# A change to a kernel

A Trainium2 kernel in Tile for eight cores. Each change is traced through the code before it is run; then its result is given, and at the end why.

## The inputs

From the reference program:

~~~python
D_MODEL = 1024
BATCH = 1
SEQ = 1024
DEPTH = 2
MIX_WIDTH = D_MODEL
CONV_CH = MIX_WIDTH // 2
CONV_WIDTH = 31
SG_CH = MIX_WIDTH - CONV_CH
SG_HEADS = 4
SG_HEAD_DIM = SG_CH // SG_HEADS
SG_CHUNK = 128
IN_AB = 2 * CONV_CH + 2 * SG_CH
DIFF_HEAD_DIM = 64
DIFF_HEADS = D_MODEL // (2 * DIFF_HEAD_DIM)
Q_BLOCK = 128
N_BUCKETS = 32
MAX_DISTANCE = 128
D_FF = 4 * D_MODEL
N_EVEN = (DEPTH + 1) // 2
N_ODD = DEPTH // 2
RMS_EPS = 1e-6
LN_EPS = 1e-5
SUBLN_EPS = 1e-5
kernel_name = "hybrid_conv_gmlp_diffattn_adaln_encoder"
_drawn_inputs = setup_float32
def setup_float32(seed: int = 0) -> dict:
    key = jax.random.key(0)
    ks = iter(jax.random.split(key, 40))
    nrm = lambda shape, s: jax.random.normal(next(ks), shape, jnp.float32) * s
    gain = lambda shape: 1.0 + nrm(shape, 0.02)
    D = D_MODEL
    return {
        "x": nrm((BATCH, SEQ, D), 1.0),
        "c": nrm((BATCH, D), 1.0),
        "mix_norm_g": gain((DEPTH, D)),
        "mix_mod_w": nrm((DEPTH, D, 3 * D), 0.5 * D ** -0.5),
        "mix_mod_b": nrm((DEPTH, 3 * D), 0.02),
        "ab_w_in": nrm((N_EVEN, D, IN_AB), D ** -0.5),
        "conv_w": nrm((N_EVEN, CONV_WIDTH, CONV_CH), CONV_WIDTH ** -0.5),
        "conv_b": nrm((N_EVEN, CONV_CH), 0.02),
        "conv_ln_g": gain((N_EVEN, CONV_CH)),
        "conv_ln_b": nrm((N_EVEN, CONV_CH), 0.02),
        "sg_ln_g": gain((N_EVEN, SG_CH)),
        "sg_ln_b": nrm((N_EVEN, SG_CH), 0.02),
        "sg_w": nrm((N_EVEN, SG_HEADS, SG_CHUNK, SG_CHUNK), SG_CHUNK ** -0.5),
        "sg_b": nrm((N_EVEN, SG_HEADS, SG_CHUNK), 0.02),
        "ab_w_out": nrm((N_EVEN, MIX_WIDTH, D), MIX_WIDTH ** -0.5),
        "attn_w_qkv": nrm((N_ODD, D, 3 * D), D ** -0.5),
        "lam_q1": nrm((N_ODD, DIFF_HEAD_DIM), 0.1),
        "lam_k1": nrm((N_ODD, DIFF_HEAD_DIM), 0.1),
        "lam_q2": nrm((N_ODD, DIFF_HEAD_DIM), 0.1),
        "lam_k2": nrm((N_ODD, DIFF_HEAD_DIM), 0.1),
        "subln_g": gain((N_ODD, 2 * DIFF_HEAD_DIM)),
        "attn_w_out": nrm((N_ODD, D, D), D ** -0.5),
        "rel_bias_table": nrm((N_BUCKETS, DIFF_HEADS), 0.2),
        "mlp_norm_g": gain((DEPTH, D)),
        "mlp_mod_w": nrm((DEPTH, D, 3 * D), 0.5 * D ** -0.5),
        "mlp_mod_b": nrm((DEPTH, 3 * D), 0.02),
        "mlp_w1": nrm((DEPTH, D, D_FF), D ** -0.5),
        "mlp_w2": nrm((DEPTH, D_FF, D), D_FF ** -0.5),
        "final_norm_g": gain((D,)),
    }
def setup_float32(seed=0):
    import zlib
    import numpy as np
    out = dict(_drawn_inputs(seed))
    spreads = {}
    factors = {'mix_norm_g': 8.0,
     'conv_b': 64.0,
     'conv_ln_g': 64.0,
     'conv_ln_b': 64.0,
     'sg_ln_g': 8.0,
     'sg_ln_b': 8.0,
     'sg_b': 8.0,
     'lam_q1': 3.654,
     'lam_q2': 5.672,
     'lam_k2': 4.53,
     'subln_g': 64.0,
     'rel_bias_table': 28.517,
     'mlp_norm_g': 4.735,
     'final_norm_g': 7.55}
    for name, (base, spread) in spreads.items():
        noise = np.random.default_rng([zlib.crc32(name.encode()), seed]).standard_normal(out[name].shape)
        drawn = base * np.exp(spread * noise) if base else spread * noise
        out[name] = __import__('jax').numpy.asarray(drawn.astype(out[name].dtype))
    for name, factor in factors.items():
        out[name] = (out[name] * factor).astype(out[name].dtype)
    return out
def setup_inputs():
    return {k: jnp.asarray(v).astype(jnp.bfloat16) for k, v in setup_float32(0).items()}
~~~

## The kernel

This version passes the check below. Parts that the changes do not touch are left out, as marked.

~~~python
import math
import ml_dtypes
import numpy as np
import concourse.bass as bass
from concourse import mybir
from concourse.replica_groups import get_hbm_peer
G = [list(range(8))]
BF = mybir.dt.bfloat16
F16 = mybir.dt.float16
F32 = mybir.dt.float32
ALU = mybir.AluOpType
AF = mybir.ActivationFunctionType
ALL8 = ("core_a", "core_b", "hbm")
LAMBDA_INIT = 0.8 - 0.6 * math.exp(-0.3)
BUCKET_STARTS = [0, 1, 2, 3, 4, 5, 6, 7, 8, 12, 16, 23, 32, 46, 64, 91]
def input_shard_spec():
    return {
        "mix_mod_w": (None, None, ALL8),
        "mlp_mod_w": (None, None, ALL8),
        "mix_mod_b": (None, ALL8),
        "mlp_mod_b": (None, ALL8),
        "mlp_w1": (None, None, "hbm"),
        "mlp_w2": (None, "hbm", None),
        "rel_bias_table": (None, ALL8),
    }
def bucket_onehot():
    rel = np.arange(2048) - 1023
    b = np.searchsorted(np.array(BUCKET_STARTS), np.abs(rel), side="right") - 1
    b = b + np.where(rel > 0, 16, 0)
    return (b[None, :] == np.arange(32)[:, None]).astype(ml_dtypes.bfloat16)
def halo_mask():
    m = np.ones((8, 128, 2), np.float32)
    m[0, :, 0] = 0.0
    m[7, :, 1] = 0.0
    return m
def kernel(tc, ins, outs):
    nc = tc.nc
    out = outs[0]
    pid = nc.partition_id()
    prev_id = (pid + 7) % 8
    next_id = (pid + 1) % 8
    ident_d = nc.inline_tensor(np.eye(128).astype(ml_dtypes.bfloat16), name="c_ident")
    onehot_d = nc.inline_tensor(bucket_onehot(), name="c_onehot")
    mask_d = nc.inline_tensor(halo_mask(), name="c_halomask")
    def pair_exchange(dst, src, _n=[0]):
        _n[0] += 1
        with tc.collective(replica_groups=G, shared_outs=[dst], sems=1, stream=f"px{_n[0]}") as cc:
            (recv,) = cc.sems
            n = 0
            for arm in tc.SwitchCoreId([mybir.EngineType.Pool], n=128):
                peer = get_hbm_peer(arm.pa)
                n = bin(peer.peer_dma_mask).count("1")
                cc.remote_dma(
                    dst, src, remote_sem=recv, pid=peer.peer_pid,
                    routing_id=peer.peer_routing_id, dma_engine_mask=peer.peer_dma_mask,
                )
            cc.wait_inc(recv, n, acquire=[dst])
    def allgather(dst, src, pattern="R p f -> S p R f"):
        with tc.collective(replica_groups=G, shared_outs=[dst], sems=1) as cc:
            (recv,) = cc.sems
            inc = cc.remote_dma_broadcast_einops(dst, src, remote_sem=recv, repeat=pattern)
            cc.wait_inc(recv, inc, acquire=[dst])
    with tc.sbuf_pool(name="main", bufs=1) as pool, tc.sbuf_pool(name="wk", bufs=2) as wk, \
            tc.tile_pool(name="dr", bufs=1, space=bass.MemoryType.DRAM) as dpool:
        mx_guard = tc.sbuf_pool(name="mx", bufs=1)
        mx = mx_guard.__enter__()
        def after(inst, other):
            tc.add_manual_dep(inst.ins, other.ins.name, mybir.DependencyInfo(
                mybir.DependencyClass.Sync, mybir.DependencyReason.DATA), reason="load order")
        def order(inst, other):
            tc.add_manual_dep(inst.ins, other.ins.name, mybir.DependencyInfo(
                mybir.DependencyClass.NoSync, mybir.DependencyReason.DATA), reason="engine order")
        queue = []
        def load(dst, src):
            half = dst.shape[1] // 2
            for h in range(2):
                c = slice(h * half, (h + 1) * half)
                i = nc.sync.dma_start(out=dst[:, c], in_=src[:, c])
                if len(queue) >= 3:
                    after(i, queue[-3])
                queue.append(i)
            return i
        cT = pool.tile([128, 8], BF, name="cT")
        nc.scalar.dma_start(out=cT[:], in_=ins["c"][0, :].rearrange("(p k) -> p k", k=8))
        ident = pool.tile([128, 128], BF, name="ident")
# ... lines 86 to 88 left out
        def load_mod(s, key, l):
            t = wk.tile([128, 8, 384], BF, name="modw", tag="modw", bufs=2)
            i = load(t[:], ins[key + "_mod_w"][l].rearrange("(p k) n -> p k n", k=8))
            modw[s] = t
            return i
        load_mod(0, "mix", 0)
        modb_t = {}
        for key in ("mix", "mlp"):
            t = pool.tile([1, 768], BF, name=f"modb_{key}")
# ... lines 98 to 101 left out
        vecA = mx.tile([16, 128], BF, name="vecA")
        nc.scalar.dma_start(out=vecA[:], in_=ins["mix_norm_g"].rearrange("l (k p) -> (l k) p", p=128))
        convw = mx.tile([124, 128], BF, name="convw")
        nc.scalar.dma_start(out=convw[:], in_=ins["conv_w"][0].rearrange("t (b c) -> (t b) c", c=128))
        x_own = mx.tile([128, 1024], BF, name="x_own")
        nc.sync.dma_start(out=x_own[:], in_=ins["x"][0, bass.ds(pid * 128, 128), :])
        x_halo = mx.tile([32, 1024], BF, name="x_halo")
        nc.sync.dma_start(out=x_halo[0:16, :], in_=ins["x"][0, bass.ds(prev_id * 128 + 112, 16), :])
        nc.sync.dma_start(out=x_halo[16:32, :], in_=ins["x"][0, bass.ds(next_id * 128, 16), :])
        def chunk(name, a, b):
            return wk.tile([128, a, b], BF, name=name, tag="wb", bufs=12)
        w_in = {}
        w_in_v = ins["ab_w_in"][0].rearrange("(k p) n -> p k n", p=128)
        def load_in(c):
            w_in[c] = chunk(f"w_in{c}", 8, 512)
            return load(w_in[c][:], w_in_v[:, :, c * 512:(c + 1) * 512])
# ... lines 118 to 121 left out
        mask = pool.tile([128, 2], F32, name="mask")
        nc.sync.dma_start(out=mask[:], in_=mask_d[bass.ds(pid, 1), :, :].rearrange("o p t -> p (o t)"))
        convb = mx.tile([1, 512], BF, name="convb")
        nc.sync.dma_start(out=convb[:], in_=ins["conv_b"][:, :])
        sgb = mx.tile([1, 512], BF, name="sgb")
        nc.sync.dma_start(out=sgb[:], in_=ins["sg_b"].rearrange("l g p -> l (g p)"))
        load_in(1)
        def load_out(key):
            v = ins[key][0].rearrange("(k p) n -> p k n", p=128)
            t = {}
            for c in (1, 0):
                t[c] = chunk(f"{key}{c}", 4, 1024)
                load(t[c][:], v[:, c * 4:c * 4 + 4, :])
            return t
        diag = [chunk(f"diag{b}", 31, 128) for b in range(4)]
        ones = pool.tile([128, 128], BF, name="ones")
        nc.vector.memset(ones[:], 1.0)
        eps6 = pool.tile([128, 1], F32, name="eps6")
        nc.vector.memset(eps6[:], 1e-6)
        mhalf = pool.tile([128, 1], F32, name="mhalf")
        nc.vector.memset(mhalf[:], -0.5)
        ident16 = pool.tile([128, 128], F16, name="ident16")
        nc.vector.tensor_copy(ident16[:], ident[:])
        dummy = pool.tile([1, 2], F32, name="dummy")
        idle = pool.tile([128, 512], BF, name="idle")
        nc.gpsimd.memset(idle[:], 0.0)
        def keep_clock(n, out_ap, behind):
            for _ in range(n):
                i = nc.tensor.matmul(out_ap, ident[:], idle[:], start=True, stop=True)
                order(i, behind)
                behind = i
            return behind
        def preload(func, src):
            return nc.scalar.activation(dummy[:, 1:2], src, func, scale=0.0, bias=eps6[0:1, :])
        gs = {}
        sh = {}
        gate = {}
        xT = pool.tile([128, 8, 128], F32, name="xT0", tag="xA")
        vecT = pool.tile([128, 49], F32, name="vecT")
        mod_ev = {}
        mod_copy = {}
        def compute_mods(ss, ps):
            n = len(ss)
            mp = ps.tile([128, 3 * n], F32, name="mp", tag="b1")
# ... lines 166 to 173 left out
            mine = pool.tile([128, 3 * n], F32, name=f"mine{ss[0]}")
            mod_copy[ss[0]] = nc.vector.tensor_copy(mine[:], mp[:])
            ev = pool.tile([128, 8, 3 * n], F32, name=f"mod{ss[0]}")
# ... lines 177 to 179 left out
        def finish_mod(s):
# ... lines 181 to 183 left out
            else:
                t = pool.tile([128, 24], F32, name=f"modf{s}")
                nc.vector.tensor_copy(t[:].rearrange("p (r j) -> p r j", j=3), ev[:, :, 3 * q:3 * q + 3])
                flat = t[:]
            sh[s] = flat[:, 0:8]
            gate[s] = flat[:, 16:24]
            goff = {0: 0, 1: 16, 2: 8, 3: 24}[s]
            g = pool.tile([128, 8], F32, name=f"gs{s}")
            i = nc.vector.scalar_tensor_tensor(g[:], flat[:, 8:16], 1.0, vecT[:, goff:goff + 8],
                                               op0=ALU.add, op1=ALU.mult)
            gs[s] = g
            return i
        def square_sum(ss, xt, m):
            sq = wk.tile([128, 128], BF, name="sq", tag="sq", bufs=3)
            nc.scalar.activation(sq[:], xt[:, m, :], AF.Square)
            return nc.tensor.matmul(ss[:], ones[:], sq[:], start=(m == 0), stop=(m == 7))
        def rstd_from(ss):
            r = wk.tile([128, 128], F32, name="rT", tag="rT", bufs=1)
            nc.scalar.activation(r[:], ss[:], AF.Abs_reciprocal_sqrt, bias=eps6[:], scale=1.0 / 1024)
            return r
        def modulate_T(dst, xt, ss, s):
            r = rstd_from(ss)
            for m in range(8):
                t = wk.tile([128, 128], F32, name="ht", tag="ht", bufs=3)
                nc.vector.scalar_tensor_tensor(t[:], xt[:, m, :], gs[s][:, m:m + 1], r[:], op0=ALU.mult, op1=ALU.mult)
                if m % 2 == 0:
                    nc.scalar.activation(dst[:, m, :], t[:], AF.Identity, bias=sh[s][:, m:m + 1])
                else:
                    nc.vector.tensor_scalar_add(dst[:, m, :], t[:], sh[s][:, m:m + 1])
        def load_mlp(l):
            w1, w2 = [], []
            w1v = ins["mlp_w1"][l].rearrange("(k p) n -> p k n", p=128)
            w2v = ins["mlp_w2"][l].rearrange("(f p) n -> p f n", p=128)
            for c in range(4):
                w1.append(chunk(f"w1_{l}_{c}", 8, 512))
                load(w1[c][:], w1v[:, :, c * 512:(c + 1) * 512])
            for c in range(4):
                w2.append(chunk(f"w2_{l}_{c}", 4, 1024))
                load(w2[c][:], w2v[:, c * 4:(c + 1) * 4, :])
            return w1, w2
        def mlp(mp_, ps, l, s, xt, ss, w1, w2, xnew, ss_last, middle=None):
            hO = mp_.tile([128, 8, 128], F16, name=f"hO{l}")
            hP = pool.tile([128, 8, 128], F16, name=f"hP{l}", tag="hP")
            modulate_T(hO, xt, ss, s)
            pair_exchange(hP[:], hO[:])
            hidO = mp_.tile([128, 16, 128], BF, name=f"hidO{l}")
            hidP = mp_.tile([128, 16, 128], BF, name=f"hidP{l}")
            fill = ps.tile([128, 512], F32, name="fill", tag="b1")
            filled = keep_clock(5, fill[:], ss_last)
            def up(h, hid, g):
                p = ps.tile([128, 4, 128], F32, name="up", tag="b1")
                for i in range(4):
                    for k in range(8):
                        mm = nc.tensor.matmul(p[:, i, :], w1[g][:, k, i * 128:(i + 1) * 128], h[:, k, :],
                                              start=(k == 0), stop=(k == 7))
                        if h is hO and i == 0 and k == 0:
                            order(mm, filled)
                t = mp_.tile([128, 4, 128], F16, name="rl", tag="rl", bufs=2)
                nc.scalar.activation(t[:], p[:], AF.Relu)
                nc.vector.tensor_tensor(hid[:, g * 4:(g + 1) * 4, :], t[:], t[:], op=ALU.mult)
            for g in (0, 1):
                up(hO, hidO, g)
            for g in range(4):
                up(hP, hidP, g)
            if middle is not None:
                middle()
            for g in (2, 3):
                up(hO, hidO, g)
            ys = mp_.tile([128, 8, 128], BF if l else F16, name=f"ys{l}")
            yr = pool.tile([128, 8, 128], BF if l else F16, name=f"yr{l}", tag="yr")
            dnp = [ps.tile([128, 4, 128], F32, name="dnp", tag="b1") for _ in range(2)]
            for f4 in range(4):
                for m in range(8):
                    for f in range(f4 * 4, f4 * 4 + 4):
                        nc.tensor.matmul(dnp[m // 4][:, m % 4, :], w2[f4][:, f % 4, m * 128:(m + 1) * 128], hidP[:, f, :],
                                         start=(f == 0 and m % 4 == 0), stop=(f == 15 and m % 4 == 3))
            for g in range(2):
                nc.scalar.activation(ys[:, g * 4:(g + 1) * 4, :], dnp[g][:], AF.Copy)
            pair_exchange(yr[:], ys[:])
            ss2 = ps.tile([128, 128], F32, name="ss", tag="ss", bufs=1)
            for m in range(8):
                p = ps.tile([128, 128], F32, name="dno", tag="b1")
                for f in range(16):
                    nc.tensor.matmul(p[:], w2[f // 4][:, f % 4, m * 128:(m + 1) * 128], hidO[:, f, :],
                                     start=(f == 0), stop=(f == 15))
                t = mp_.tile([128, 128], F32, name="yt", tag="yt", bufs=8)
                nc.vector.scalar_tensor_tensor(t[:], yr[:, m, :], gate[s][:, m:m + 1], xt[:, m, :],
                                               op0=ALU.mult, op1=ALU.add)
                nc.vector.scalar_tensor_tensor(xnew[:, m, :], p[:], gate[s][:, m:m + 1], t[:],
                                               op0=ALU.mult, op1=ALU.add)
                ss_mm = square_sum(ss2, xnew, m)
            return ss2, ss_mm
        with tc.psum_pool(name="psA", bufs=7) as ps:
            preload(AF.Sigmoid, eps6[0:1, :])
            sig_c = pool.tile([128, 8], F32, name="sig_c")
            nc.scalar.activation(sig_c[:], cT[:], AF.Sigmoid)
            cact = pool.tile([128, 8], F16, name="cact")
            nc.vector.tensor_tensor(cact[:], cT[:], sig_c[:], op=ALU.mult)
            cwp = ps.tile([128, 124], BF, name="cwp", tag="b1")
            nc.tensor.transpose(cwp[:], convw[:], ident[0:124, 0:124])
            cwT = mx.tile([128, 124], F32, name="cwT")
            nc.vector.tensor_copy(cwT[:], cwp[:])
            cwb = mx.tile([128, 124], BF, name="cwb")
            nc.vector.tensor_copy(cwb[:], cwp[:])
            def build_diag(eng, b, lo, hi, behind=None):
                i = None
                if eng is nc.gpsimd:
                    taps = cwb[:].rearrange("p (t b) -> p t b", b=4)[:, lo:hi, b:b + 1]
                    i = eng.affine_select(out=diag[b][:, lo:hi, :], in_=taps.to_broadcast([128, hi - lo, 128]),
                                          pattern=[[0, hi - lo], [-1, 128]], compare_op=ALU.is_equal, fill=0.0,
                                          base=0, channel_multiplier=1)
                    if behind is not None:
                        order(i, behind)
                    return i
                for t in range(lo, hi):
                    q = t * 4 + b
                    if eng is nc.scalar:
                        i = nc.scalar.activation(diag[b][:, t, :], ident[:], AF.Copy, scale=cwT[:, q:q + 1])
                    else:
# ... lines 303 to 307 left out
            with tc.high_priority():
                compute_mods([0], ps)
                after(w_in0b, mod_copy[0])
                vp = ps.tile([128, 16], BF, name="vp", tag="b1")
                nc.tensor.transpose(vp[:], vecA[:], ident[0:16, 0:16])
                nc.vector.tensor_copy(vecT[:, 0:16], vp[:])
            def row_rstd(dst, ss, n, eps, rows):
                nc.vector.tensor_scalar(dst, ss, 1.0 / n, eps, op0=ALU.mult, op1=ALU.add)
                nc.gpsimd.tensor_tensor(dst, dst, mhalf[0:rows, :], op=ALU.pow)
            with tc.high_priority():
                junk = mx.tile([128, 1024], BF, name="junk")
                ssx = mx.tile([128, 1], F32, name="ssx")
                nc.scalar.activation(junk[:], x_own[:], AF.Square, accum_out=ssx[:])
                ssh = mx.tile([32, 1], F32, name="ssh")
                junkh = mx.tile([32, 1024], BF, name="junkh")
                nc.scalar.activation(junkh[:], x_halo[:], AF.Square, accum_out=ssh[:])
                rx = mx.tile([128, 1], F32, name="rx")
                row_rstd(rx[:], ssx[:], 1024, 1e-6, 128)
                rh = mx.tile([32, 1], F32, name="rh")
                row_rstd(rh[:], ssh[:], 1024, 1e-6, 32)
                xr = mx.tile([128, 1024], F16, name="xr")
                nc.vector.tensor_scalar_mul(xr[:], x_own[:], rx[:])
                xrh = mx.tile([32, 1024], F16, name="xrh")
                xr_last = nc.vector.tensor_scalar_mul(xrh[:], x_halo[:], rh[:])
            build_diag(nc.vector, 0, 6, 12, xr_last)
            with tc.high_priority():
                pT = {}
                for m0 in (0, 3, 6):
                    pt = ps.tile([128, 3, 160], F32, name="pT", tag="b1")
# ... lines 337 to 345 left out
            sgw = mx.tile([128, 4, 128], BF, name="sgw")
            nc.sync.dma_start(out=sgw[:], in_=ins["sg_w"][0].rearrange("g p q -> p g q"))
            vecB = mx.tile([33, 128], BF, name="vecB")
# ... lines 349 to 353 left out
            sglg = mx.tile([128, 512], BF, name="sglg")
            nc.sync.dma_start(out=sglg[:], in_=ins["sg_ln_g"][0:1, :].to_broadcast([128, 512]))
            sglb = mx.tile([128, 512], BF, name="sglb")
# ... lines 357 to 360 left out
            with tc.high_priority():
                hT = mx.tile([128, 8, 160], F16, name="hT")
# ... lines 363 to 373 left out
            with tc.high_priority():
                aT = mx.tile([128, 4, 160], F16, name="aT")
                pvs = []
                for b in range(4):
                    pv = ps.tile([128, 160], F32, name="pv", tag="b1")
# ... lines 379 to 382 left out
                for b in range(4):
                    pg = ps.tile([128, 160], F32, name="pg", tag="b1")
# ... lines 385 to 387 left out
                    sg_ = mx.tile([128, 160], F32, name="sigg", bufs=2)
# ... lines 389 to 392 left out
            pc = ps.tile([128, 512], F32, name="pc", tag="b1")
# ... lines 394 to 399 left out
            sc = mx.tile([128, 8], F32, name="sc")
            cv = mx.tile([128, 512], F32, name="cv")
            nc.vector.tensor_scalar(cv[:], pc[:], 1.0, None, op0=ALU.mult, op1=ALU.add, accum_out=sc[:, 0:1])
            junk3 = mx.tile([128, 512], F32, name="junk3")
            nc.scalar.activation(junk3[:], pc[:], AF.Square, accum_out=sc[:, 1:2])
            def row_ln(sum_ap, sq_ap, mu, r, tmp, n, eps):
                nc.vector.tensor_scalar_mul(mu, sum_ap, 1.0 / n)
                nc.vector.tensor_tensor(tmp, mu, mu, op=ALU.mult)
                nc.vector.scalar_tensor_tensor(r, sq_ap, 1.0 / n, tmp, op0=ALU.mult, op1=ALU.subtract)
                nc.vector.tensor_scalar(r, r, 0.0, eps, op0=ALU.max, op1=ALU.add)
                nc.gpsimd.tensor_tensor(r, r, mhalf[:], op=ALU.pow)
            row_ln(sc[:, 0:1], sc[:, 1:2], sc[:, 2:3], sc[:, 3:4], sc[:, 4:5], 512, 1e-5)
            cn = mx.tile([128, 512], F16, name="cn")
            nc.vector.tensor_scalar(cn[:], cv[:], sc[:, 2:3], sc[:, 3:4], op0=ALU.subtract, op1=ALU.mult)
            sgp = ps.tile([128, 4, 128], BF, name="sgp", tag="b1")
            for g in range(4):
                nc.tensor.transpose(sgp[:, g, :], sgw[:, g, :], ident[:])
            sgwT = mx.tile([128, 4, 128], BF, name="sgwT")
            nc.scalar.activation(sgwT[:], sgp[:], AF.Copy)
            vpB = ps.tile([128, 33], BF, name="vpB", tag="b1")
            nc.tensor.transpose(vpB[:], vecB[:], ident[0:33, 0:33])
            nc.vector.tensor_copy(vecT[:, 16:49], vpB[:])
            pX = ps.tile([128, 8, 128], BF, name="pX", tag="b1")
# ... lines 423 to 425 left out
            catT = mx.tile([128, 8, 128], F16, name="catT")
            pz = ps.tile([128, 512], F32, name="pz", tag="b1")
            for k in range(8):
                nc.tensor.matmul(pz[:], hT[:, k, 16:144], w_in[3][:, k, :], start=(k == 0), stop=(k == 7))
            ev = mx.tile([128, 512], F32, name="erfv")
            nc.scalar.activation(ev[:], pz[:], AF.Erf, scale=math.sqrt(0.5))
            wv = mx.tile([128, 512], F32, name="wv")
            st = mx.tile([128, 8], F32, name="st")
            nc.vector.scalar_tensor_tensor(wv[:], ev[:], 1.0, pz[:], op0=ALU.add, op1=ALU.mult, accum_out=st[:, 0:1])
            junk2 = mx.tile([128, 512], BF, name="junk2")
            nc.scalar.activation(junk2[:], wv[:], AF.Square, accum_out=st[:, 1:2])
            row_ln(st[:, 0:1], st[:, 1:2], st[:, 2:3], st[:, 3:4], st[:, 4:5], 512, 4e-5)
            vn = mx.tile([128, 512], F16, name="vn")
# ... lines 439 to 441 left out
            pu = ps.tile([128, 4, 128], F32, name="pu", tag="b1")
# ... lines 443 to 446 left out
            eu = mx.tile([128, 4, 128], F32, name="erfu")
            nc.scalar.activation(eu[:], pu[:], AF.Erf, scale=math.sqrt(0.5))
            uu = mx.tile([128, 4, 128], F32, name="uu")
            nc.vector.scalar_tensor_tensor(uu[:], eu[:], 1.0, pu[:], op0=ALU.add, op1=ALU.mult)
            compute_mods([1], ps)
            psg = ps.tile([128, 4, 128], F32, name="psg", tag="b1")
# ... lines 453 to 456 left out
            for b in range(4):
                pcT = ps.tile([128, 128], F16, name="pcT", tag="b1")
                nc.tensor.transpose(pcT[:], cn[:, b * 128:(b + 1) * 128], ident16[:])
                s_ = mx.tile([128, 128], F32, name="sgm", bufs=2)
                nc.scalar.activation(s_[:], pcT[:], AF.Sigmoid, scale=vecT[:, 40 + b:41 + b], bias=vecT[:, 44 + b:45 + b])
                l_ = mx.tile([128, 128], F32, name="lin", bufs=2)
# ... lines 463 to 467 left out
            xT1 = pool.tile([128, 8, 128], F32, name="xT1", tag="xB")
            finish_mod(1)
            ss1 = ps.tile([128, 128], F32, name="ss", tag="ss", bufs=1)
            for m in range(8):
                py = ps.tile([128, 128], F32, name="py", tag="b1")
# ... lines 473 to 478 left out
            xT2 = pool.tile([128, 8, 128], F32, name="xT2", tag="xA")
            load_mod(2, "mix", 1)
            load_mod(3, "mlp", 1)
            tabc = pool.tile([32, 1], BF, name="tabc")
            nc.sync.dma_start(out=tabc[:], in_=ins["rel_bias_table"][:, :])
            lamv = pool.tile([128, 4, 64], BF, name="lamv")
            for i, nm in enumerate(["lam_q1", "lam_k1", "lam_q2", "lam_k2"]):
                nc.sync.dma_start(out=lamv[:, i, :], in_=ins[nm][0:1, :].to_broadcast([128, 64]))
            wq = pool.tile([128, 8, 3, 128], BF, name="wq")
            wqv = ins["attn_w_qkv"][0].rearrange("(k p) n -> p k n", p=128)
            for j in range(3):
                load(wq[:, :, j, :], wqv[:, :, bass.ds(pid * 128 + j * 1024, 128)])
            mx_guard.__exit__(None, None, None)
            biasT = pool.tile([128, 1920], BF, name="biasT")
            with tc.sbuf_pool(name="mlp0", bufs=1, reuse_waits="tile") as mp_:
                onehot = mp_.tile([32, 2048], BF, name="onehot")
                nc.sync.dma_start(out=onehot[:], in_=onehot_d[:])
                def middle():
                    compute_mods([2, 3], ps)
                    finish_mod(2)
                    finish_mod(3)
                    tabb = mp_.tile([32, 128], BF, name="tabb")
                    nc.vector.tensor_copy(tabb[:], tabc[:].to_broadcast([32, 128]))
                    vd = dpool.tile([128 * 2048], BF, name="vd")
                    vrow = mp_.tile([128, 2048], BF, name="vrow")
                    for c in range(4):
                        pb = ps.tile([128, 512], F32, name="pb", tag="b1")
                        nc.tensor.matmul(pb[:], tabb[:], onehot[:, c * 512:(c + 1) * 512], start=True, stop=True)
                        nc.scalar.activation(vrow[:, c * 512:(c + 1) * 512], pb[:], AF.Copy)
                    nc.gpsimd.dma_start(out=vd[:].rearrange("(p n) -> p n", n=2048), in_=vrow[:])
                    nc.gpsimd.dma_start(out=biasT[:], in_=vd[127:127 + 128 * 2047].rearrange("(p n) -> p n", n=2047)[:, 0:1920])
                ss2, ss2_mm = mlp(mp_, ps, 0, 1, xT1, ss1, w1_0, w2_0, xT2, ss1_mm, middle)
                hA = pool.tile([128, 8, 128], F16, name="hA", tag="hA")
                modulate_T(hA, xT2, ss2, 2)
                exp_set = preload(AF.Exp, hA[0:1, 7, 0:1])
        big = pool.tile([128, 8, 8, 128], F16, name="big", tag="big")
        with tc.collective(replica_groups=G, shared_outs=[big[:]], sems=4) as cc:
            for c in range(4):
                inc = cc.remote_dma_broadcast_einops(
                    big[:, :, 2 * c:2 * c + 2, :], hA[:, 2 * c:2 * c + 2, :], remote_sem=cc.sems[c],
                    repeat="R p k f -> S p R k f")
                cc.wait_inc(cc.sems[c], inc, acquire=[big[:, :, 2 * c:2 * c + 2, :]])
        with tc.sbuf_pool(name="at", bufs=1, reuse_waits="tile") as at:
            qz = [at.tile([128, 8, 128], F16, name=f"qz{j}") for j in range(2)]
            nc.gpsimd.memset(qz[0][64:128, :, :], 0.0)
            nc.gpsimd.memset(qz[1][0:64, :, :], 0.0)
            kT = at.tile([128, 8, 128], F16, name="kT")
            vv = at.tile([128, 8, 128], BF, name="vv")
            nlam = at.tile([128, 1], F32, name="nlam")
            oT = at.tile([128, 8, 128], BF, name="oT")
            gsub = at.tile([128, 1], F32, name="gsub")
            nc.vector.tensor_scalar_mul(gsub[:], vecT[:, 48:49], 1.0 - LAMBDA_INIT)
            la = at.tile([128, 4], F32, name="la")
            lj = at.tile([128, 64], F32, name="lj")
            for i in range(2):
                nc.vector.tensor_tensor_reduce(out=lj[:], in0=lamv[:, 2 * i, :], in1=lamv[:, 2 * i + 1, :], scale=1.0,
                                               scalar=0.0, op0=ALU.mult, op1=ALU.add, accum_out=la[:, i:i + 1])
            order(nc.scalar.activation(la[:, 2:4], la[:, 0:2], AF.Exp), exp_set)
            nc.vector.scalar_tensor_tensor(nlam[:], la[:, 3:4], -LAMBDA_INIT, la[:, 2:3], op0=ALU.add, op1=ALU.subtract)
            nc.vector.tensor_scalar(nlam[:], nlam[:], 6.0e4, -6.0e4, op0=ALU.min, op1=ALU.max)
            with tc.psum_pool(name="psC", bufs=1) as ps:
                S, L, P, D, T, A, PO, OB, ST, POT = {}, {}, {}, {}, {}, {}, {}, {}, {}, {}
                last = {}
                def seq(key, inst):
                    if key in last:
                        order(inst, last[key])
                    last[key] = inst
                    return inst
                def scores(i, j):
                    if not 0 <= i < 8:
                        return
                    S[i, j] = ps.tile([128, 1024], F32, name="S", tag="S", bufs=2)
                    for hh in range(2):
                        seq("pe", nc.tensor.matmul(
                            S[i, j][:, hh * 512:(hh + 1) * 512], qz[j][:, i, :],
                            kT[:, hh * 4:(hh + 1) * 4, :], start=True, stop=True))
                def logits(i, j):
                    if not 0 <= i < 8:
                        return
                    if j == 0:
                        ST[i] = at.tile([128, 12], F32, name="ast", bufs=8)
                    boff = (7 - i) * 128
                    L[i, j] = at.tile([128, 1024], F32, name="L", bufs=3)
                    seq("dve", nc.vector.tensor_tensor_reduce(
                        out=L[i, j][:], in0=S[i, j][:], in1=biasT[:, boff:boff + 1024], scale=-1.0,
                        scalar=3.0e38, op0=ALU.add, op1=ALU.min, accum_out=ST[i][:, j:j + 1]))
                def softmax(i, j):
                    if not 0 <= i < 8:
                        return
                    P[i, j] = at.tile([128, 1024], F16, name=f"p{j}", bufs=3)
                    seq("act", nc.scalar.activation(P[i, j][:], L[i, j][:], AF.Exp, scale=-1.0, bias=ST[i][:, j:j + 1],
                                                    accum_out=ST[i][:, 4 + j:5 + j]))
                def weights(i):
                    if not 0 <= i < 8:
                        return
                    seq("dve", nc.vector.reciprocal(ST[i][:, 6:8], ST[i][:, 4:6]))
                    eng, key = (nc.vector, "dve") if i == 7 else (nc.gpsimd, "pool")
                    d0 = at.tile([128, 128], F16, name="d0", bufs=2)
                    seq(key, eng.tensor_scalar_mul(d0[:], ident16[:], ST[i][:, 6:7]))
                    d1 = at.tile([128, 128], F16, name="d1", bufs=2)
                    seq(key, eng.tensor_scalar(d1[:], ident16[:], ST[i][:, 7:8], nlam[:], op0=ALU.mult, op1=ALU.mult))
                    D[i] = (d0, d1)
                def mix(i, half):
                    if not 0 <= i < 8:
                        return
                    T[i, half] = ps.tile([128, 4, 128], F32, name="T", tag="T", bufs=3)
                    for b in range(4):
                        for j in range(2):
                            c = half * 4 + b
                            seq("pe", nc.tensor.matmul(T[i, half][:, b, :], P[i, j][:, c * 128:(c + 1) * 128], D[i][j][:],
                                                       start=(j == 0), stop=(j == 1)))
                def copy_act(i):
                    if 0 <= i < 8:
                        A[i] = at.tile([128, 8, 128], BF, name="aTt", bufs=2)
                        seq("act", nc.scalar.activation(A[i][:, 0:4, :], T[i, 0][:], AF.Copy))
                def copy_dve(i):
                    if 0 <= i < 8:
                        seq("dve", nc.vector.tensor_copy(A[i][:, 4:8, :], T[i, 1][:]))
                def values(i):
                    if not 0 <= i < 8:
                        return
                    PO[i] = ps.tile([128, 128], F32, name="po", tag="po", bufs=1)
                    for n, b in enumerate(range(8)):
                        seq("pe", nc.tensor.matmul(PO[i][:], A[i][:, b, :], vv[:, b, :], start=(n == 0), stop=(n == 7)))
                def square(i):
                    if not 0 <= i < 8:
                        return
                    sqj = at.tile([128, 128], F32, name="sqj", bufs=2)
                    seq("act", nc.scalar.activation(sqj[:], OB[i][:], AF.Square, accum_out=ST[i][:, 9:10]))
                def take(i):
                    if 0 <= i < 8:
                        OB[i] = at.tile([128, 128], F32, name="oraw", bufs=4)
                        seq("dve", nc.vector.tensor_copy(OB[i][:], PO[i][:]))
                def norm(i):
                    if not 0 <= i < 8:
                        return
                    seq("pool", nc.gpsimd.tensor_scalar(ST[i][:, 10:11], ST[i][:, 9:10], 1.0 / 128, 1e-5, op0=ALU.mult, op1=ALU.add))
                    seq("pool", nc.gpsimd.tensor_tensor(ST[i][:, 11:12], ST[i][:, 10:11], mhalf[:], op=ALU.pow))
                    ob = at.tile([128, 128], BF, name="ob", bufs=8)
                    eng, key = (nc.vector, "dve") if i == 7 else (nc.gpsimd, "pool")
                    seq(key, eng.tensor_scalar_mul(ob[:], OB[i][:], ST[i][:, 11:12]))
                    OB[i] = ob
                def flips(a, b):
                    pot = ps.tile([128, 4, 128], BF, name="pot", tag="T", bufs=3)
                    for i in range(a, b):
                        seq("pe", nc.tensor.transpose(pot[:, i - a, :], OB[i][:], ident[:]))
                    seq("act", nc.scalar.activation(oT[:, a:b, :], pot[:, 0:b - a, :], AF.Copy, scale=gsub[:]))
                fill = ps.tile([128, 512], F32, name="fill", tag="T", bufs=3)
                filled = keep_clock(12, fill[:], ss2_mm)
                pq = ps.tile([128, 1024], F32, name="pq", tag="S", bufs=2)
                pk = ps.tile([128, 1024], F32, name="pk", tag="S", bufs=2)
                for k in range(8):
                    for j, pp in ((0, pq), (1, pk)):
                        for hh in range(2):
                            mm = nc.tensor.matmul(pp[:, hh * 512:(hh + 1) * 512], wq[:, k, j, :], big[:, hh * 4:(hh + 1) * 4, k, :],
                                                  start=(k == 0), stop=(k == 7))
                            if k == 0:
                                order(mm, filled)
                for hh in range(2):
                    c = slice(hh * 512, (hh + 1) * 512)
                    nc.scalar.activation(qz[0][0:64, hh * 4:(hh + 1) * 4, :].rearrange("p a b -> p (a b)"), pq[0:64, c], AF.Copy, scale=0.125)
                    nc.vector.tensor_scalar_mul(qz[1][64:128, hh * 4:(hh + 1) * 4, :].rearrange("p a b -> p (a b)"), pq[64:128, c], 0.125)
                    nc.scalar.activation(kT[:, hh * 4:(hh + 1) * 4, :].rearrange("p a b -> p (a b)"), pk[:, c], AF.Copy)
                def project_v(hh):
                    pv2 = ps.tile([128, 4, 128], F32, name="pv2", tag="T", bufs=3)
                    for i in range(4):
                        for k in range(8):
                            seq("pe", nc.tensor.matmul(pv2[:, i, :], big[:, hh * 4 + i, k, :], wq[:, k, 2, :],
                                                       start=(k == 0), stop=(k == 7)))
                    return seq("act", nc.scalar.activation(vv[:, hh * 4:(hh + 1) * 4, :], pv2[:], AF.Copy))
                project_v(0)
                scores(0, 0)
                scores(0, 1)
                v_copy = project_v(1)
                queue.append(v_copy)
                queue.append(v_copy)
                queue.append(v_copy)
                awo = load_out("attn_w_out")
                w1_1, w2_1 = load_mlp(1)
                for s in range(11):
                    logits(s, 0)
# ... lines 660 to 678 left out
                fill = ps.tile([128, 512], F32, name="fill", tag="T", bufs=3)
                filled = keep_clock(6, fill[:], last["pe"])
                preload(AF.Abs_reciprocal_sqrt, oT[0:1, 7, 0:1])
            oall = pool.tile([128, 8, 128], BF, name="oall")
            with tc.collective(replica_groups=G, shared_outs=[oall[:]], sems=1) as cc:
                (recv,) = cc.sems
                inc = cc.remote_dma_broadcast_einops(oall[:], oT[:], remote_sem=recv, rearrange="R P S F -> S P R F")
                cc.wait_inc(recv, inc, acquire=[oall[:]])
        xT3 = pool.tile([128, 8, 128], F32, name="xT3", tag="xB")
        with tc.psum_pool(name="psD", bufs=7) as ps, tc.sbuf_pool(name="mlp1", bufs=1, reuse_waits="tile") as mp_:
            ss3 = ps.tile([128, 128], F32, name="ss", tag="ss", bufs=1)
            for m in range(8):
                py = ps.tile([128, 128], F32, name="py", tag="b1")
                for k in range(8):
                    mm = nc.tensor.matmul(py[:], awo[k // 4][:, k % 4, m * 128:(m + 1) * 128], oall[:, k, :],
                                          start=(k == 0), stop=(k == 7))
                    if m == 0 and k == 0:
                        order(mm, filled)
                nc.vector.scalar_tensor_tensor(xT3[:, m, :], py[:], gate[2][:, m:m + 1], xT2[:, m, :],
                                               op0=ALU.mult, op1=ALU.add)
                ss3_mm = square_sum(ss3, xT3, m)
            xT4 = pool.tile([128, 8, 128], F32, name="xT4", tag="xA")
            ss4, _ = mlp(mp_, ps, 1, 3, xT3, ss3, w1_1, w2_1, xT4, ss3_mm)
            r = rstd_from(ss4)
            yT = mp_.tile([128, 8, 128], BF, name="yT")
            for m in range(8):
                nc.vector.scalar_tensor_tensor(yT[:, m, :], xT4[:, m, :], vecT[:, 32 + m:33 + m], r[:],
                                               op0=ALU.mult, op1=ALU.mult)
            pf = ps.tile([128, 8, 128], BF, name="pf", tag="b1")
            for m in range(8):
                nc.tensor.transpose(pf[:, m, :], yT[:, m, :], ident[:])
            yrow = pool.tile([128, 1024], BF, name="yrow", tag="hA")
            nc.scalar.activation(yrow[:].rearrange("p (m f) -> p m f", m=8), pf[:], AF.Copy)
        fin = pool.tile([128, 8, 1024], BF, name="fin", tag="big")
        allgather(fin[:], yrow[:])
        for h in range(2):
            eng = nc.sync if h == 0 else nc.scalar
            eng.dma_start(out=out[0].rearrange("(r p) f -> p r f", p=128)[:, h * 4:(h + 1) * 4, :], in_=fin[:, h * 4:(h + 1) * 4, :])
~~~

## The check

Each version is built for the chip and then run in the instruction-level simulator with its race detector on. The run must end, and the outputs must be finite and agree with the reference within bounds. A version can fail by a data race, a semaphore race, a deadlock, NaN or inf, wrong values, a read of memory that it has not written, or a refusal by the build. The simulator fills memory that was never written with NaN and refuses most reads of bytes that still belong to an earlier tile. Tile gives a tile its slot at its first write; tiles of one tag take their slots in the order in which the code first writes them, while other ready work may be reordered; a deadlock over slots is found when the kernel is built. The race detector takes semaphore waits and drains, with what follows from them, as order. Queue order serves between TensorE's matmuls and transposes, except in the row-tile case below; on another engine it does not order a compute instruction's write after an earlier compute instruction's read, whatever the distance. It also counts as data races, when nothing orders them, two engines on one PSUM bank and 32-partition quadrant, reads included; two matmuls from different row tiles of one tiling mode into one bank and quadrant; and two Pool instructions in which different Q7 cores both read or both write the same 16 partitions, the cores being counted from each operand's start partition. A wait on an engine's compute instruction covers its earlier compute instructions. Most reads of SBUF or PSUM bytes last written under another tensor's name are refused, padding included.

## Change 1, to the kernel above

~~~diff
--- before.py
+++ after.py
@@ -3,7 +3,7 @@
 import numpy as np
 import concourse.bass as bass
 from concourse import mybir
-from concourse.replica_groups import get_hbm_peer
+from concourse.replica_groups import get_cc_xor_peer_info, get_hbm_peer
 G = [list(range(8))]
 BF = mybir.dt.bfloat16
 F16 = mybir.dt.float16
@@ -221,6 +221,43 @@
                 w2.append(chunk(f"w2_{l}_{c}", 4, 1024))
                 load(w2[c][:], w2v[:, c * 4:(c + 1) * 4, :])
             return w1, w2
+        def last_down(mp_, ps, s, xt, w2, hid, yr):
+            ssc = ps.tile([128, 1], F32, name="ssc", tag="ss", bufs=1)
+            xb = mp_.tile([128, 8, 128], BF, name="xb")
+            pf = {}
+            done = None
+            def rows(m, behind):
+                sq = wk.tile([128, 128], BF, name="sq", tag="sq", bufs=3)
+                nc.scalar.activation(sq[:], xb[:, m, :], AF.Square)
+                if m % 4 == 0:
+                    pf[m // 4] = ps.tile([128, 4, 128], F32, name="pf", tag="b1")
+                tr = nc.tensor.matmul(pf[m // 4][:, m % 4, :], xb[:, m, :], dgain[:, m, :], start=True, stop=True)
+                order(tr, behind)
+                sm = nc.tensor.matmul(ssc[:], sq[:], ones[:, 0:1], start=(m == 0), stop=(m == 7))
+                order(sm, tr)
+                if m == 3:
+                    nc.scalar.activation(u1[:, 0:512], pf[0][:].rearrange("p a b -> p (a b)"), AF.Copy)
+                if m == 5:
+                    nc.scalar.activation(u1[:, 512:768], pf[1][:, 0:2, :].rearrange("p a b -> p (a b)"), AF.Copy)
+                if m == 7:
+                    nc.vector.tensor_copy(u2[:, 0:256], pf[1][:, 2:4, :].rearrange("p a b -> p (a b)"))
+                return sm
+            for m in range(8):
+                p = ps.tile([128, 128], F32, name="dno", tag="b1")
+                for f in range(16):
+                    mm = nc.tensor.matmul(p[:], w2[f // 4][:, f % 4, m * 128:(m + 1) * 128], hid[:, f, :],
+                                          start=(f == 0), stop=(f == 15))
+                    if f == 0 and done is not None:
+                        order(mm, done)
+                t = mp_.tile([128, 128], F32, name="yt", tag="yt", bufs=8)
+                nc.vector.scalar_tensor_tensor(t[:], yr[:, m, :], gate[s][:, m:m + 1], xt[:, m, :],
+                                               op0=ALU.mult, op1=ALU.add)
+                nc.vector.scalar_tensor_tensor(xb[:, m, :], p[:], gate[s][:, m:m + 1], t[:],
+                                               op0=ALU.mult, op1=ALU.add)
+                if m:
+                    done = rows(m - 1, mm)
+            rows(7, done)
+            nc.scalar.activation(u2[:, 256:258].bitcast(F32), ssc[:], AF.Abs_reciprocal_sqrt, bias=eps6[:], scale=1.0 / 1024)
         def mlp(mp_, ps, l, s, xt, ss, w1, w2, xnew, ss_last, middle=None):
             hO = mp_.tile([128, 8, 128], F16, name=f"hO{l}")
             hP = pool.tile([128, 8, 128], F16, name=f"hP{l}", tag="hP")
@@ -260,6 +297,8 @@
             for g in range(2):
                 nc.scalar.activation(ys[:, g * 4:(g + 1) * 4, :], dnp[g][:], AF.Copy)
             pair_exchange(yr[:], ys[:])
+            if l:
+                return last_down(mp_, ps, s, xt, w2, hidO, yr)
             ss2 = ps.tile([128, 128], F32, name="ss", tag="ss", bufs=1)
             for m in range(8):
                 p = ps.tile([128, 128], F32, name="dno", tag="b1")
@@ -511,13 +550,18 @@
                 hA = pool.tile([128, 8, 128], F16, name="hA", tag="hA")
                 modulate_T(hA, xT2, ss2, 2)
                 exp_set = preload(AF.Exp, hA[0:1, 7, 0:1])
-        big = pool.tile([128, 8, 8, 128], F16, name="big", tag="big")
-        with tc.collective(replica_groups=G, shared_outs=[big[:]], sems=4) as cc:
+        bigA = pool.tile([128, 8, 6, 128], F16, name="bigA", tag="bigA")
+        bigB = pool.tile([128, 8, 258], F16, name="bigB", tag="bigB")
+        bigs = [bigA[:, :, 2 * c:2 * c + 2, :] for c in range(3)]
+        bigs.append(bigB[:, :, 0:256].rearrange("p r (k f) -> p r k f", k=2))
+        def normed(r, k):
+            return bigs[k // 2][:, r, k % 2, :]
+        with tc.collective(replica_groups=G, shared_outs=[bigA[:], bigB[:]], sems=4) as cc:
             for c in range(4):
                 inc = cc.remote_dma_broadcast_einops(
-                    big[:, :, 2 * c:2 * c + 2, :], hA[:, 2 * c:2 * c + 2, :], remote_sem=cc.sems[c],
+                    bigs[c], hA[:, 2 * c:2 * c + 2, :], remote_sem=cc.sems[c],
                     repeat="R p k f -> S p R k f")
-                cc.wait_inc(cc.sems[c], inc, acquire=[big[:, :, 2 * c:2 * c + 2, :]])
+                cc.wait_inc(cc.sems[c], inc, acquire=[bigs[c]])
         with tc.sbuf_pool(name="at", bufs=1, reuse_waits="tile") as at:
             qz = [at.tile([128, 8, 128], F16, name=f"qz{j}") for j in range(2)]
             nc.gpsimd.memset(qz[0][64:128, :, :], 0.0)
@@ -623,6 +667,12 @@
                     for i in range(a, b):
                         seq("pe", nc.tensor.transpose(pot[:, i - a, :], OB[i][:], ident[:]))
                     seq("act", nc.scalar.activation(oT[:, a:b, :], pot[:, 0:b - a, :], AF.Copy, scale=gsub[:]))
+                dgain = pool.tile([128, 8, 128], BF, name="dgain")
+                fgain = pool.tile([128, 8], BF, name="fgain")
+                nc.vector.tensor_copy(fgain[:], vecT[:, 32:40])
+                nc.gpsimd.affine_select(out=dgain[:], in_=fgain[:].rearrange("p (m o) -> p m o", o=1).to_broadcast([128, 8, 128]),
+                                        pattern=[[0, 8], [-1, 128]], compare_op=ALU.is_equal, fill=0.0,
+                                        base=0, channel_multiplier=1)
                 fill = ps.tile([128, 512], F32, name="fill", tag="T", bufs=3)
                 filled = keep_clock(12, fill[:], ss2_mm)
                 pq = ps.tile([128, 1024], F32, name="pq", tag="S", bufs=2)
@@ -630,7 +680,7 @@
                 for k in range(8):
                     for j, pp in ((0, pq), (1, pk)):
                         for hh in range(2):
-                            mm = nc.tensor.matmul(pp[:, hh * 512:(hh + 1) * 512], wq[:, k, j, :], big[:, hh * 4:(hh + 1) * 4, k, :],
+                            mm = nc.tensor.matmul(pp[:, hh * 512:(hh + 1) * 512], wq[:, k, j, :], normed(slice(hh * 4, hh * 4 + 4), k),
                                                   start=(k == 0), stop=(k == 7))
                             if k == 0:
                                 order(mm, filled)
@@ -643,7 +693,7 @@
                     pv2 = ps.tile([128, 4, 128], F32, name="pv2", tag="T", bufs=3)
                     for i in range(4):
                         for k in range(8):
-                            seq("pe", nc.tensor.matmul(pv2[:, i, :], big[:, hh * 4 + i, k, :], wq[:, k, 2, :],
+                            seq("pe", nc.tensor.matmul(pv2[:, i, :], normed(hh * 4 + i, k), wq[:, k, 2, :],
                                                        start=(k == 0), stop=(k == 7)))
                     return seq("act", nc.scalar.activation(vv[:, hh * 4:(hh + 1) * 4, :], pv2[:], AF.Copy))
                 project_v(0)
@@ -679,6 +729,8 @@
                 fill = ps.tile([128, 512], F32, name="fill", tag="T", bufs=3)
                 filled = keep_clock(6, fill[:], last["pe"])
                 preload(AF.Abs_reciprocal_sqrt, oT[0:1, 7, 0:1])
+            u1 = pool.tile([128, 768], BF, name="u1", tag="hA")
+            u2 = pool.tile([128, 258], BF, name="u2")
             oall = pool.tile([128, 8, 128], BF, name="oall")
             with tc.collective(replica_groups=G, shared_outs=[oall[:]], sems=1) as cc:
                 (recv,) = cc.sems
@@ -697,20 +749,36 @@
                 nc.vector.scalar_tensor_tensor(xT3[:, m, :], py[:], gate[2][:, m:m + 1], xT2[:, m, :],
                                                op0=ALU.mult, op1=ALU.add)
                 ss3_mm = square_sum(ss3, xT3, m)
-            xT4 = pool.tile([128, 8, 128], F32, name="xT4", tag="xA")
-            ss4, _ = mlp(mp_, ps, 1, 3, xT3, ss3, w1_1, w2_1, xT4, ss3_mm)
-            r = rstd_from(ss4)
-            yT = mp_.tile([128, 8, 128], BF, name="yT")
-            for m in range(8):
-                nc.vector.scalar_tensor_tensor(yT[:, m, :], xT4[:, m, :], vecT[:, 32 + m:33 + m], r[:],
-                                               op0=ALU.mult, op1=ALU.mult)
-            pf = ps.tile([128, 8, 128], BF, name="pf", tag="b1")
-            for m in range(8):
-                nc.tensor.transpose(pf[:, m, :], yT[:, m, :], ident[:])
-            yrow = pool.tile([128, 1024], BF, name="yrow", tag="hA")
-            nc.scalar.activation(yrow[:].rearrange("p (m f) -> p m f", m=8), pf[:], AF.Copy)
-        fin = pool.tile([128, 8, 1024], BF, name="fin", tag="big")
-        allgather(fin[:], yrow[:])
-        for h in range(2):
-            eng = nc.sync if h == 0 else nc.scalar
-            eng.dma_start(out=out[0].rearrange("(r p) f -> p r f", p=128)[:, h * 4:(h + 1) * 4, :], in_=fin[:, h * 4:(h + 1) * 4, :])
+            mlp(mp_, ps, 1, 3, xT3, ss3, w1_1, w2_1, None, ss3_mm)
+        fin1 = pool.tile([128, 8, 768], BF, name="fin1", tag="bigA")
+        fin2 = pool.tile([128, 8, 258], BF, name="fin2", tag="bigB")
+        with tc.collective(replica_groups=G, shared_outs=[fin1[:], fin2[:]], sems=2, stream="gather") as cc:
+            for part, (f, u) in enumerate(((fin1, u1), (fin2, u2))):
+                for arm in tc.SwitchCoreId([mybir.EngineType.Pool], n=256):
+                    rank = arm.logical % 8
+                    if rank:
+                        peer = get_cc_xor_peer_info(core_id=arm.logical % 128, xor_bit=rank, node_id_4=arm.node_id_4)
+                        cc.remote_dma(
+                            f[:, rank, :], u[:], remote_sem=cc.sems[part], pid=peer.peer_pid,
+                            routing_id=peer.peer_routing_id, dma_engine_mask=peer.peer_dma_mask,
+                        )
+                    else:
+                        if part == 0:
+                            cc.wait_entry_barrier(synchronizes=[])
+                        n = sum(bin(get_cc_xor_peer_info(core_id=arm.logical % 128 + r, xor_bit=r,
+                                                         node_id_4=arm.node_id_4).peer_dma_mask).count("1")
+                                for r in range(1, 8))
+                        cc.wait_inc(cc.sems[part], n, acquire=[f[:]])
+        with tc.sbuf_pool(name="fop", bufs=1, reuse_waits="tile") as fop:
+            for r in range(8):
+                fo = fop.tile([128, 1024], BF, name="fo", bufs=8)
+                a = u1[:] if r == 0 else fin1[:, r, :]
+                b = u2[:] if r == 0 else fin2[:, r, :]
+                rs = b[:, 256:258].bitcast(F32)
+                if r in (3, 6):
+                    nc.scalar.activation(fo[:, 0:768], a, AF.Copy, scale=rs)
+                    nc.scalar.activation(fo[:, 768:1024], b[:, 0:256], AF.Copy, scale=rs)
+                else:
+                    nc.vector.tensor_scalar_mul(fo[:, 0:768], a, rs)
+                    nc.vector.tensor_scalar_mul(fo[:, 768:1024], b[:, 0:256], rs)
+                nc.sync.dma_start(out=out[0, r * 128:(r + 1) * 128, :], in_=fo[:])
~~~

### Trace

1. The hunks in order:
 - The import adds `get_cc_xor_peer_info`.
 - New `last_down`: PSUM `ssc` (tag `ss`), `pf` and `dno` (tag `b1`), and SBUF `xb`, `sq`, `yt`, `u1`, `u2`.
 - `mlp` returns `last_down(...)` when `l` is 1.
 - `big` is split into `bigA` [128,8,6,128] and `bigB` [128,8,258]. The four broadcasts write `bigs[c]`, and the q/k and v projections read through `normed`.
 - `dgain` and `fgain` are built before the attention projections.
 - `u1` takes tag `hA`, and `u2` is new.
 - The tail drops `xT4`, `yT`, `yrow` and the allgather. It adds `fin1` (tag `bigA`), `fin2` (tag `bigB`), a two-semaphore gather inside `SwitchCoreId`, and eight scaled `fo` tiles stored to `out`.

2. Does the split of `big` keep the indices? `normed(r, k)` returns `bigs[k // 2][:, r, k % 2, :]`. For k=0 this is bigA chunk 0, row 0. For k=5 it is bigA columns 4:6, row 1, which is column 5. For k=7 it is bigB elements 128:256. Broadcast `c` fills `bigs[c]`, for c=3 the view of `bigB[:, :, 0:256]`. Every element that the projections read is therefore written and acquired by `wait_inc(cc.sems[c], ..., acquire=[bigs[c]])`. Elements 256:258 of bigB are written by no line. No projection reads them.

3. Is `dgain` a legal diagonal? `fgain` is a bf16 copy of `vecT[:, 32:40]`, the same columns that the removed tail used as gain. The `affine_select` keeps an element where p - j equals 0 and fills 0.0 elsewhere. It runs on Pool, SBUF to SBUF. The matmul with `xb[:, m, :]` as stationary gives token rows by channel j, each value times its gain: a transpose and a gain in one. Both operands are bf16 and the output is fp32 in PSUM, which the Trainium skill's PSUM page allows.

4. `last_down`, first trips. m=0: sixteen matmuls fill `dno` 0, and DVE writes `xb[:, 0, :]`. m=1: sixteen more fill `dno` 1, then `rows(0, mm)` places `tr` into pf[0][:, 0, :] and `sm` into ssc with start. m=2 starts behind `done`. Middle, m=4: `rows(3)` completes pf[0], and ScalarE copies 512 columns to `u1`. Last: `rows(7, done)` writes pf[1][:, 3, :], and `ssc` stops. The order edges all point to earlier PE instructions, so they form no cycle.

5. Slots: tag `b1` has 7 buffers. Two go to `pf`; `dno` tiles cycle through the rest and are freed by DVE's `scalar_tensor_tensor`, which waits on `yr`, `xt` and `p`. `ssc` takes the single `ss` slot after `ss3`, whose reader is `rstd_from` at the head of `mlp`. No slot wait depends on a later instruction. 7+1 makes the 8 banks.

6. Can ScalarE read pf[1][:, 0:2, :] at m=5 while PE writes slot 2 at m=6 in the same bank? These are one tensor and one bank, and Tile serialises two engines on one bank within a tensor, so the pair is ordered. Each `tr` has `start=True`, which clears bits and not data, and nothing accumulates across `tr`s. `ssc` accumulates alone in its own bank, so its bits survive from m=0 to m=7.

7. `u2[:, 256:258].bitcast(F32)` starts at byte 512, a multiple of 4. In `fin2`, row r puts it at r*516+512, for r=7 byte 4124, also a multiple of 4. The operand is [128,1] fp32, a legal scalar. `u1` is 1536 bytes in the 2048-byte `hA` slot; `hA`'s readers, the broadcast and `preload`, are long behind. SBUF growth is small: `dgain` 2048 bytes, `u2` 516, `bigA` plus `bigB` 16416 against 16384. `fop` opens after `mlp1` closes.

8. The gather. `rank = arm.logical % 8` is the executing core's own number, not a loop over destinations. Rank 1 sends to the peer at xor 1, rank 5 to the peer at xor 5, rank 7 at xor 7. Each of these is core 0 of the group. The destination is `f[:, rank, :]`. The wait sits in the `else` arm, rank 0 only, and `n` sums masks of senders `arm.logical % 128 + r` for r=1..7, which agrees with that reading. Per semaphore, core 0 waits for exactly the seven incoming transfers. The two parts use separate semaphores, so one cannot fill the other's count.

9. On core 0, slots 1..7 of `fin1` and `fin2` are filled. Slot 0 is not, and r=0 is replaced by `u1[:]` and `u2[:]`. Is every later read on core 0 covered? Yes: r=1..7 are acquired by `acquire=[f[:]]`.

10. What happens on cores 1..7? The loop `for r in range(8)` stands outside the switch, so every core executes it. On core 3 the r=1 trip reads `a = fin1[:, 1, :]` and `b = fin2[:, 1, :]`. Who writes those bytes on core 3? The only writers of `fin1` and `fin2` are the remote DMAs, all aimed at core 0. Core 3 receives none and executes no `wait_inc`. The removed `allgather(fin[:], yrow[:])` used `S p R f`, which filled `fin` on all eight cores; the new code has no counterpart.

11. What do the bytes hold there? `fin1` takes the slot of `bigA` by tag, so its bytes on core 3 were last written under the name `bigA` by the hA broadcasts. `fin2` takes the slot of `bigB`. The scalar `rs = b[:, 256:258].bitcast(F32)` falls on the two elements of each `bigB` row that step 2 found unwritten. So DVE's `tensor_scalar_mul(fo[:, 0:768], a, rs)` at r=1 reads one operand that belongs to an earlier tile and another that no live tensor wrote. The check refuses most reads of bytes last written under another tensor's name, padding included. No line limits the loop to rank 0.

12. Could only core 0's result matter? The printed lines do not say which core's `out` is compared, but the refusal concerns the read, and it occurs on seven cores whatever becomes of their output. `wait_entry_barrier(synchronizes=[])` in the rank 0 arm has unprinted semantics, and nothing is rested on it.

13. Ranking: the stale read of `fin1`/`fin2` on cores 1..7 is met on every schedule at their r=1 trip. A NaN through `rs` would only follow if that read were let through. The new PSUM work, slots and alignments close. The forecast is a refused read of memory that the core never received; the remaining doubt is whether those seven cores are held to the read check.

Verdict before the run: it reads memory that it has not written, or goes out of bounds (chance of passing: 25 in 100).

### Result

The version produced NaN or inf.

~~~text
concourse.bass_interp.WorkerFailure: Worker process crashed during simulation: 2 (exit code 1), 5 (exit code 1), 6 (exit code 1), 7 (exit code 1), 8 (exit code 1)
Worker 2 raised bass_rust.NonfiniteError: u2_2582 has 1 nan elements, 0.0030281007751937986%
(The other workers' errors are in this exception's `raised`, and on stderr.)
~~~

## Trying a fix

Worker 2's line reports 1 NaN in `u2_2582`, 0.003028%, which is 1 of 128 × 258 = 33024 bf16 elements. `last_down` stores an fp32 reciprocal root through `u2[:, 256:258].bitcast(F32)`, and the gather then reads `u2[:]` as bf16. The low 16 bits of a finite fp32 number can have all exponent bits set, a bf16 NaN; that bitcast set it off. The other workers' errors are not printed. A repair can carry the factor as finite bf16 numbers: a rounded part and its remainder, summed in fp32 by the reader, so every view stays truthful. Steps 10 and 11 name a further gap, `fin1` and `fin2` unwritten on cores 1 to 7. Writing zeros before the gather covers it, where the receiver's readiness can follow.

~~~diff
--- before.py
+++ after.py
@@ -258,5 +258,8 @@
                     done = rows(m - 1, mm)
             rows(7, done)
-            nc.scalar.activation(u2[:, 256:258].bitcast(F32), ssc[:], AF.Abs_reciprocal_sqrt, bias=eps6[:], scale=1.0 / 1024)
+            rs32 = mp_.tile([128, 1], F32, name="rs32")
+            nc.scalar.activation(rs32[:], ssc[:], AF.Abs_reciprocal_sqrt, bias=eps6[:], scale=1.0 / 1024)
+            nc.vector.tensor_copy(u2[:, 256:257], rs32[:])
+            nc.vector.tensor_tensor(u2[:, 257:258], rs32[:], u2[:, 256:257], op=ALU.subtract)
         def mlp(mp_, ps, l, s, xt, ss, w1, w2, xnew, ss_last, middle=None):
             hO = mp_.tile([128, 8, 128], F16, name=f"hO{l}")
@@ -753,4 +756,6 @@
         fin1 = pool.tile([128, 8, 768], BF, name="fin1", tag="bigA")
         fin2 = pool.tile([128, 8, 258], BF, name="fin2", tag="bigB")
+        nc.vector.memset(fin1[:], 0.0)
+        nc.vector.memset(fin2[:], 0.0)
         with tc.collective(replica_groups=G, shared_outs=[fin1[:], fin2[:]], sems=2, stream="gather") as cc:
             for part, (f, u) in enumerate(((fin1, u1), (fin2, u2))):
@@ -775,5 +780,7 @@
                 a = u1[:] if r == 0 else fin1[:, r, :]
                 b = u2[:] if r == 0 else fin2[:, r, :]
-                rs = b[:, 256:258].bitcast(F32)
+                rst = fop.tile([128, 1], F32, name="rst", bufs=8)
+                nc.vector.tensor_tensor(rst[:], b[:, 256:257], b[:, 257:258], op=ALU.add)
+                rs = rst[:]
                 if r in (3, 6):
                     nc.scalar.activation(fo[:, 0:768], a, AF.Copy, scale=rs)
~~~

Both carried numbers are finite bf16, and their sum restores the factor to about 17 bits, far finer than the bf16 output. The zeros give cores 1 to 7 written bytes to read. The new risks are the order of the zeros against the remote writes on core 0, which rests on `shared_outs`, and a comparison of the other cores' `out`, which would then show wrong values. The added tiles take little space. A pass is somewhat likelier than not. Chance of passing: 58 in 100.

The patched version passed the check.

The run confirms that the patch ends the non-finite report; the patched version was not run on a chip. The patch cures what the check reported: the factor travels as two finite bf16 values, giving up fp32's last bits for roughly 17. The memsets were not tested alone; a remote write that nothing orders after them would be a race, so the pass means that the gather follows them on core 0. On cores 1 to 7 they only give the reads written bytes: by step 8's reading these cores store zeros for `r` of 1 to 7, which a comparison would refuse, so by that reading their outputs are not compared.

## Why change 1 failed

The deciding rule is that every element that a checked read covers has to be finite in the dtype of that read, here bf16. That this covers an intermediate tile is taken from the message; whether the store or a later read raised it is not printed. A half with all exponent bits set is a NaN only where its fraction is not zero; with a zero fraction it is an infinity. In the original kernel the root lived in the F32 tile `rT`.

On a chip the bytes would be copied uncast and read back as fp32, so only the checker objects.

The trace in hindsight. The forecast missed: the run ended in `u2`, a tile the trace had cleared. Step 7 decided it: it tested alignment and "a legal scalar", both true, without asking how the declared BF dtype reads the fp32's low half. Step 13 looked for NaN only behind the stale read, in "A NaN through `rs` would only follow if that read were let through": the NaN lay in the core's own `u2`, which `last_down` writes before the gather, and needed no such read. Whether the stale read is "met on every schedule" stays unsettled: the one printed error, worker 2's, is the non-finite `u2`.

Steps 10 and 11 name a second fault, whose refusal the printed message does not show; four workers' errors are not printed. The patched version lacks it, since memsets fill `fin1` and `fin2` first. As one run tested both changes together, that doubt stays open for the failing version. Step 8 reads `arm.logical` as the executing core, an inference.

To carry over. When a change packs fp32 scalars into a bf16 tile through a bitcast, check what each half reads as wherever the tile is read in its own dtype, as the gather reads `u2[:]`, because the message counts its NaN among the bf16 elements. Carrying the scalar as a bf16 value and its bf16 remainder, summed in fp32 by the reader, avoids it.
